# A change to a kernel

A Trainium2 kernel in raw Bass. Each change is traced through the code before it is run; then its result is given, and at the end why.

## The inputs

From the reference program:

~~~python
D_MODEL = 1024
BATCH = 1
SEQ = 128
DEPTH = 2
DEC_BATCH = 1
DEC_SEQ = 256
PAST_LEN = 128
GRID_W = 64
N_EVEN = (DEPTH + 1) // 2
N_ODD = DEPTH // 2
CHUNK = 128
Q_BLOCK = 128
RET_HEADS = 4
RET_DK = 128
RET_DV = 128
ML_HEADS = 4
ML_DK = 128
ML_DV = 128
GQA_HEADS = 8
GQA_KV_HEADS = 2
GQA_HD = 64
DIFF_HEADS = 4
DIFF_DH = 64
ROPE_THETA = 10000.0
PEER_HEADS = 8
N_KEYS = 128
N_EXPERTS = N_KEYS * N_KEYS
PK_DIM = 256
PK_TOPK = 16
PEER_BLOCK = 128
N_MOD = 6
ALPHA = (2 * DEPTH) ** 0.25
BETA = (8 * DEPTH) ** -0.25
LN_EPS = 1e-5
RMS_EPS = 1e-6
EVEN_WIDTHS = (RET_HEADS * RET_DK, RET_HEADS * RET_DK, RET_HEADS * RET_DV, RET_HEADS * RET_DV,
               ML_HEADS * ML_DK, ML_HEADS * ML_DK, ML_HEADS * ML_DV, ML_HEADS * ML_DV, 4 * ML_HEADS)
EVEN_IN = sum(EVEN_WIDTHS)
EVEN_MIX = RET_HEADS * RET_DV + ML_HEADS * ML_DV
ODD_IN = sum(ODD_WIDTHS)
ODD_MIX = GQA_HEADS * GQA_HD + DIFF_HEADS * 2 * DIFF_DH
~~~

The reference program's inputs, by name, type and shape:

~~~text
x_prompt: float32 [1, 128, 1024]
x_sample: float32 [1, 256, 1024]
state_ret: float32 [1, 1, 2, 4, 128, 128]
state_mlstm_C: float32 [1, 1, 2, 4, 128, 128]
state_mlstm_n: float32 [1, 1, 2, 4, 128]
state_mlstm_m: float32 [1, 1, 2, 4]
cache_gqa_k: float32 [1, 1, 128, 2, 64]
cache_gqa_v: float32 [1, 1, 128, 2, 64]
cache_diff_k: float32 [1, 1, 128, 4, 2, 64]
cache_diff_v: float32 [1, 1, 128, 4, 128]
c: float32 [1, 1024]
c_ctx: float32 [1024]
ada_w: float32 [2, 1024, 6144]
ada_b: float32 [2, 6144]
ln_g: float32 [2, 2, 1024]
ln_b: float32 [2, 2, 1024]
even_w_in: float32 [1, 1024, 4112]
even_b_gate: float32 [1, 16]
ret_decay_logit: float32 [1, 2, 4]
ret_gn_g: float32 [1, 512]
ml_gn_g: float32 [1, 512]
even_w_out: float32 [1, 1024, 1024]
odd_w_in: float32 [1, 1024, 2304]
q_norm_g: float32 [1, 64]
k_norm_g: float32 [1, 64]
diff_lambda: float32 [1, 4, 64]
diff_subln_g: float32 [1, 128]
odd_w_out: float32 [1, 1024, 1024]
peer_w_q: float32 [2, 1024, 2048]
peer_sub_keys: float32 [2, 2, 128, 128]
peer_u: float32 [2, 16384, 1024]
peer_v: float32 [2, 16384, 1024]
~~~

## The kernel

This version passes the check below. Parts that the changes do not touch are left out, as marked.

~~~python
from contextlib import ExitStack
import math
import numpy as np
import concourse.bass as bass
from concourse import mybir
from concourse.alu_op_type import AluOpType as ALU
F32 = mybir.dt.float32
F32R = mybir.dt.float32r
BF16 = mybir.dt.bfloat16
F16 = mybir.dt.float16
U32 = mybir.dt.uint32
ACT = mybir.ActivationFunctionType
AX = mybir.AxisListType.X
P = 128
D = 1024
KB = D // P
TT = 3
T = TT * P
DEPTH = 2
N_MOD = 6
H = 4
HW = H * P
GQ_HEADS, KV_HEADS, HD = 8, 2, 64
ROPE_HEADS = 26
PH = 8
TOPK = 16
N_KEYS = 128
CH = 512
# ... lines 29 to 33 left out
ALPHA = (2 * DEPTH) ** 0.25
LN_EPS = 1e-5
# ... lines 36 to 39 left out
COND = (0, 1, 1)
# ... lines 41 to 48 left out
        self.eng, self.sem, self.n = eng, sem, 0
    def mark(self, ins):
        self.n += 1
        ins.then_inc(self.sem, 1)
    def wait(self):
        self.eng.wait_ge(self.sem, self.n)
    def seq(self, ins):
        self.mark(ins)
        self.wait()
def build(nc, I, O):
# ... lines 59 to 68 left out
    def sb(st, name, shape, dt=F32):
        return st.enter_context(nc.sbuf_tensor(unique(name), shape, dt))
    def ps(st, name, shape, dt=F32):
        return st.enter_context(nc.psum_tensor(unique(name), shape, dt))
    def sem(st, name):
        s = nc.alloc_semaphore(unique(name))
        taken_sems.append(s)
        return s
    with top:
        X = sb(top, "X", [P, TT, D])
# ... lines 79 to 83 left out
        GATE = sb(top, "GATE", [P, 2, D])
        LNC = sb(top, "ln_cols", [P, 2, DEPTH * 2, KB])
        FOLD = sb(top, "ln_fold", [P, 2, KB, 2])
# ... lines 87 to 146 left out
                ROW = sb(st, "mod_rows", [P, 2, HALF_COLS])
                PICK = sb(st, "mod_pick", [P, 32])
# ... lines 149 to 184 left out
                    sem(st, n) for n in ("x_turned", "x_taken", "first_mod_made", "ht_made", "h_split"))
# ... lines 186 to 415 left out
                    def high_part(n):
                        act.wait_ge(w_in[n % SLOTS], 16 * (n // SLOTS + 1))
                        if n >= PARTS:
                            act.wait_ge(item_done, items(n - PARTS + 1))
                        act.activation(WH[:, n % PARTS], W[:, n % SLOTS], ACT.Copy).then_inc(w_hi, 1)
# ... lines 421 to 546 left out
                    def low_part(n):
                        dve.wait_ge(w_hi, n + 1)
                        dve.tensor_tensor(WL[:, n % PARTS], W[:, n % SLOTS], WH[:, n % PARTS].bitcast(F32), ALU.subtract).then_inc(w_lo, 1)
# ... lines 550 to 734 left out
        def norm_apply(act, t, S, root_in, root_out, scaled, normed):
            act.wait_ge(root_in, t + 1)
            act.activation(S[2][:, t, 2:3], S[2][:, t, 2:3], ACT.Sqrt).then_inc(root_out, 1)
            act.wait_ge(scaled, t + 1)
            for half in range(2):
                x = X[:, t, half * CH:(half + 1) * CH]
                act.activation(x, x, ACT.Identity, scale=S[2][:, t, 2:3], bias=S[2][:, t, 3:4]).then_inc(normed, 1)
        def turn_tile(pe, PO, t, normed, turned):
            for half in range(2):
                pe.wait_ge(normed, 2 * t + half + 1)
                for kb in range(4):
                    at = (4 * half + kb) * P
                    mm = pe.transpose(PO[:, t, half, kb * P:(kb + 1) * P], X[:, t, at:at + P], ident)
                mm.then_inc(turned, 1)
        def fold_tile(act, PO, HT, t, turned, taken, halves=1):
            c = COND[t]
            for half in range(halves):
                act.wait_ge(turned, 2 * t + half + 1)
                for kb in range(4):
                    ins = act.activation(HT[:, t, 4 * half + kb, :], PO[:, t, half, kb * P:(kb + 1) * P], ACT.Identity,
                                         scale=FOLD[:, 0, 4 * half + kb, c:c + 1], bias=FOLD[:, 1, 4 * half + kb, c:c + 1])
            ins.then_inc(taken, 1)
        def split_tile(dve, v, PO, HT, HH, HL, t, turned, taken):
            at, c = slice(t * P, (t + 1) * P), COND[t]
            dve.wait_ge(turned, 2 * t + 2)
            for kb in range(4, KB):
                v.mark(dve.tensor_scalar(HT[:, t, kb, :], PO[:, t, 1, (kb - 4) * P:(kb - 3) * P], FOLD[:, 0, kb, c:c + 1],
                                         FOLD[:, 1, kb, c:c + 1], ALU.mult, ALU.add))
            v.wait()
# ... lines 764 to 769 stand in the diff
                pool.tensor_tensor(X[:, t, :], X[:, t, :], LN[:, 0, :], ALU.mult).then_inc(step, 1)
                pool.wait_ge(step, t + 1)
                pool.tensor_tensor(X[:, t, :], X[:, t, :], LN[:, 1, :], ALU.add).then_inc(done, 1)
# ... lines 773 to 780 stand in the diff
                ML = nc.alloc_sbuf_tensor_at(unique("mix_lo"), [P, TT, KB, P], F32R, offset=at)[:, :, :, :]
# ... lines 782 to 784 left out
                HS = sb(st, "head_stats", [P, TT * H, 6])
# ... lines 786 to 793 stand in the diff
                                         "taken", "w_hi_ready", "w_lo_ready", "ret_first_done", "ret_done", "f_done"))
# ... lines 795 to 806 left out
                def _(pe):
# ... lines 808 to 823 left out
                    for n in range(2):
# ... lines 825 to 829 left out
                        mm.then_inc((ret_first, ret_done)[n], 1)
                    for t in range(TT):
                        pe.wait_ge(taken, t + 1)
# ... lines 833 to 845 stand in the diff
# ... lines 846 to 848 left out
                        act.activation(high(n, k, 2), W[:, n, k:k + 2, :], ACT.Copy).then_inc(w_hi, 1)
# ... lines 850 to 866 left out
# ... lines 867 to 878 stand in the diff
                    def w_low(p):
                        n, k = PIECES[p]
                        if p >= MADE:
                            dve.wait_ge(w_hi, p - MADE + 1)
# ... lines 883 to 918 left out
# ... lines 919 to 932 stand in the diff
                ML = nc.alloc_sbuf_tensor_at(unique("mix_lo"), [P, TT, KB, P], F32R, offset=at)[:, :, :, :]
                WH = [nc.alloc_sbuf_tensor_at(unique("w_out_hi"), [P, 4, CH], F32R, offset=ROOM + o)[:, :, :] for o in (160256, 168448)]
# ... lines 935 to 946 stand in the diff
# ... lines 947 to 956 left out
                def _(pe):
# ... lines 958 to 974 left out
                    for t in range(TT):
                        for half in range(2):
# ... lines 977 to 985 stand in the diff
                            if t == TT - 1 and k == 3:
                                turn_tile(pe, PF, 0, normed, x_turned)
# ... lines 988 to 993 stand in the diff
                        n, k = divmod(2 * p, KB)
# ... lines 995 to 1001 stand in the diff
                        act.wait_ge(turned, n + 1)
                        act.activation(MH[:, 4 * half:4 * half + 4, t * P:(t + 1) * P],
                                       PT[:, n % 2, :].rearrange("p (k l) -> p k l", k=4), ACT.Copy).then_inc(mix_hi, 1)
# ... lines 1005 to 1015 left out
# ... lines 1016 to 1027 stand in the diff
                    def w_low(p):
                        n, k = divmod(2 * p, KB)
                        dve.wait_ge(w_hi, p + 1)
                        dve.tensor_tensor(low(n, k, 2), W[:, n, k:k + 2, :], high(n, k, 2).bitcast(F32), ALU.subtract).then_inc(w_lo, 1)
# ... lines 1032 to 1048 left out
                    w_low(6)
# ... lines 1050 to 1061 stand in the diff
            def at(self, name, offset, shape, dt=F32):
                n = math.prod(shape[1:]) * (2 if dt in (BF16, F16) else 4)
                assert offset % 32 == 0 and offset + n <= self.size, (name, offset, n, self.size)
                return nc.alloc_sbuf_tensor_at(unique(name), shape, dt, offset=self.base + offset)[(slice(None),) * len(shape)]
        EARLY = 72
        SEL_N = 2 * PH
        TAIL_N, GATE_N, LAST_N = (11, 4, 4, 4), T // 16, 5
        IN_TURN = [2 if h % 6 == 2 else 1 for h in range(GATE_N)]
        assert SEL_N + sum(TAIL_N) + sum(IN_TURN) + LAST_N == EARLY
        def hidden_products(pe, PH_, UH, UL, HH, HL, n, uh, ul, g_done, h_done):
# ... lines 1072 to 1076 left out
            for k in range(KB):
                for part, (u, x) in enumerate(((UH, HH), (UH, HL), (UL, HH))):
                    mm = pe.matmul(PH_[:, b, 0:T], u[:, b, k * P:(k + 1) * P], x[:, k, :],
# ... lines 1080 to 1097 stand in the diff
                    if o < M.wq and o + n > M.wq:
                        o = M.wq + 16384 + 1024
                    if name == "is_digit":
# ... lines 1101 to 1106 stand in the diff
                NT_ = TT * PH * TOPK
                DI = M.at("digits", M.wq, [P, 4, NT_], U32)
# ... lines 1109 to 1119 left out
                (qh, ql, q_done, q_taken, s_done, s_taken, s_used, v_step, e_in, e_out, picked, turned, pk_taken, lr_ready,
                 w_done, w_taken) = (sem(st, n) for n in (
                    "wq_hi_ready", "wq_lo_ready", "q_done", "q_taken", "s_done", "s_taken", "s_used", "v_step", "e_in", "e_out",
                    "picked", "turned", "pick_taken", "one_hots_ready", "w_done", "w_taken"))
                v_gate, ln_in, x_step, x_back, cols_made, gate_rows, gate_taken = (sem(st, n) for n in (
                    "gate_split", "ln_rows_in", "x_step", "x_restored", "gate_cols_made", "gate_rows", "gate_taken"))
                w_out = [sem(st, f"w_stored{n}") for n in range(2)]
                early = ExitStack()
                PQ = ps(early, "q_ps", [P, 2, CH])
                PS = ps(early, "score_ps", [P, CH])
                if ada is not None:
                    PIECES, SLOTS = 4 * ADA_CH, 4
                    AW = M.at("ada_w_ring", M.v0, [P, SLOTS, 4, 256])
                    ROW, PICK = take["mod_rows"], take["mod_pick"]
                    PR = ps(early, "mod_row_ps", [P, 2, CH])
                    PM = ps(early, "mod_ps", [P, N_MOD * KB * 2])
                    aw_in = [sem(st, f"ada_w_in{n}") for n in range(SLOTS)]
                    aw_used, row_done, row_ready, mod_turned, rows_zero, pick_made, mod_made = (sem(st, n) for n in (
# ... lines 1138 to 1198 left out
                @block.tensor
# ... lines 1200 to 1208 stand in the diff
                                               start=(k == 0 and part == 0), stop=(k == KB - 1 and part == 2))
                        mm.then_inc(q_done, 1)
                    def scores(b):
# ... lines 1212 to 1219 left out
                    def mod_piece(m):
                        half, kg = divmod(m, 2)
                        pe.wait_ge(aw_in[m % SLOTS], 16 * (m // SLOTS + 1))
                        g, q = divmod(half, 4)
                        if kg == 0 and q == 0 and g >= 2:
                            pe.wait_ge(row_ready, g - 1)
                        for i in range(4):
# ... lines 1227 to 1236 stand in the diff
                        if t:
# ... lines 1238 to 1252 left out
                    def gate_row(r):
# ... lines 1254 to 1258 left out
                            pe.wait_ge(gate_taken, r)
# ... lines 1260 to 1281 stand in the diff
                            mod_turn(g)
# ... lines 1283 to 1293 left out
                    for h in range(GATE_N):
# ... lines 1295 to 1297 left out
# ... lines 1298 to 1306 stand in the diff
                        act.wait_ge(wq_in[b // 2 % 2], 16 * (b // 4 + 1))
                        if b >= 2:
                            act.wait_ge(q_done, b - 1)
                        act.activation(WQH[:, b % 2], WQ[:, b // 2 % 2, :, b % 2 * P:b % 2 * P + P], ACT.Copy).then_inc(qh, 1)
# ... lines 1311 to 1320 left out
                    def high_part(n):
                        if n % JC == 0:
                            act.wait_ge(u_in[n // JC % 2], 16 * (n // (2 * JC) + 1))
                        act.activation(UH[:, n % 2, :], U[n // JC % 2][:, n % JC, :], ACT.Copy).then_inc(uh, 1)
# ... lines 1325 to 1343 left out
                    def spread_rows(q):
                        act.wait_ge(w_done, q + 1)
                        g, k = divmod(q, 8)
                        if k == 0 and g >= 2:
# ... lines 1348 to 1357 stand in the diff
                            query_high(b + 2)
# ... lines 1359 to 1389 left out
                def _(dve):
# ... lines 1391 to 1395 left out
                    def low_part(n):
                        dve.wait_ge(uh, n + 1)
                        dve.tensor_tensor(UL[:, n % 2, :], U[n // JC % 2][:, n % JC, :], UH[:, n % 2, :].bitcast(F32),
                                          ALU.subtract).then_inc(ul, 1)
# ... lines 1400 to 1478 left out
                    def one_hots(h):
# ... lines 1480 to 1489 left out
                        for part, g in enumerate((G1, G2)):
                            ins = dve.tensor_tensor(pairs(R[:, h % 3, part]), pairs(R[:, h % 3, 1]), each(g), ALU.mult)
# ... lines 1492 to 1494 left out
                    if ada is not None:
# ... lines 1496 to 1503 stand in the diff
# ... lines 1504 to 1543 left out
                    low_part(n + 2)
# ... lines 1545 to 1554 stand in the diff
                            low_part(n)
# ... lines 1556 to 1561 left out
                    while n < EARLY + 2:
# ... lines 1563 to 1569 stand in the diff
                VH, VL = (M.at(n, M.phase + o, [P, 2, D], F32R) for n, o in (("v_hi", 28672), ("v_lo", 36864)))
# ... lines 1571 to 1573 left out
                S = (M.at("ln_tmp", M.phase + 65536, [P, D]), M.at("ln_stats", M.phase + 69632, [P, 2, 6]),
# ... lines 1575 to 1583 left out
                V, W = (V0, V1), (W0, W1)
# ... lines 1585 to 1645 left out
                def _(pe):
                    def hidden(n):
                        hidden_products(pe, PH_, UH, UL, HH, HL, n, uh, ul, g_done, h_done)
                    def outs(o, t):
                        ah, al, vh_, vl_ = (x[:, o % 2] for x in (AH, AL, VH, VL)) if o < LATE else (x[:, o - LATE] for x in (AHX, ALX, VHX, VLX))
                        for c in range(2):
                            for part, (a, x) in enumerate(((ah, vh_), (ah, vl_), (al, vh_))):
# ... lines 1653 to 1659 stand in the diff
                        pe.wait_ge(a_done, o + 1)
# ... lines 1661 to 1687 left out
                    def high_part(n):
                        if n % JC == 0:
                            act.wait_ge(u_in[n // JC % 2], 16 * (n // (2 * JC) + 1))
                        act.activation(UH[:, n % 2, :], U[n // JC % 2][:, n % JC, :], ACT.Copy).then_inc(uh, 1)
# ... lines 1692 to 1752 left out
                def _(dve):
                    v = Steps(dve, v_step)
                    def low_part(n):
                        dve.wait_ge(uh, n + 1)
                        dve.tensor_tensor(UL[:, n % 2, :], U[n // JC % 2][:, n % JC, :], UH[:, n % 2, :].bitcast(F32),
                                          ALU.subtract).then_inc(ul, 1)
# ... lines 1759 to 1805 left out
                    else:
                        x, t = X[:, TT - 1, :], TT - 1
                        dve.wait_ge(row_in, 32)
                        for half in range(2):
                            c = slice(half * CH, (half + 1) * CH)
                            v.seq(dve.scalar_tensor_tensor(x[:, c], x[:, c], S[2][:, t, 0:1], LN[:, 0, c], ALU.subtract, ALU.mult))
                            dve.scalar_tensor_tensor(x[:, c], x[:, c], S[2][:, t, 2:3], LN[:, 1, c], ALU.mult, ALU.add).then_inc(x_last, 1)
                        dve.wait_ge(x_last, 2)
# ... lines 1814 to 1820 stand in the diff
            HL = M.at("h_lo", 24576, [P, KB, T], F32R)
            U = tuple(M.at(f"u_slot{n}", M.u + 16384 * n, [P, JC, KB * P]) for n in range(2))
            WQ = M.at("peer_wq", M.wq, [P, 2, KB, 256])
            KEY = M.at("keys_t", M.wq + 16384, [P, 2, N_KEYS])
            u_in = [sem(st, f"u_in{n}") for n in range(2)]
            wq_in = [sem(st, f"peer_w_in{n}") for n in range(2)]
            key_in = sem(st, "key_in")
# ... lines 1828 to 1839 stand in the diff
                HD = nc.dram_tensor(unique("hidden_early"), [P, EARLY // 4, 4, T], F32).ap()
                hg_out = [sem(st, f"hidden_stored{n}") for n in range(2)]
# ... lines 1842 to 1848 stand in the diff
            with ExitStack() as st:
                SLOTS, PARTS, NW = len(w_in), 2, W[0].shape[-1]
# ... lines 1851 to 1923 left out
                    def high_part(n):
                        act.wait_ge(w_in[n % SLOTS], 16 * (n // SLOTS + 1))
                        act.wait_ge(done, TT * (n - PARTS + 1) - TAKEN)
                        for a in range(0, KB, 4):
                            act.activation(WH[n % PARTS][:, a:a + 4], W[n % SLOTS][:, a:a + 4], ACT.Copy).then_inc(w_hi, 1)
# ... lines 1929 to 1947 left out
                    def low_part(n):
                        for a in range(0, KB, 4):
                            if n >= READY:
                                dve.wait_ge(w_hi, 2 * (n - READY) + a // 4 + 1)
                            dve.tensor_tensor(WL[n % PARTS][:, a:a + 4], W[n % SLOTS][:, a:a + 4], WH[n % PARTS][:, a:a + 4].bitcast(F32),
                                              ALU.subtract).then_inc(w_lo, 1)
# ... lines 1954 to 2004 left out
                QT = sb(st, "q_t", [P, 8, T])
# ... lines 2006 to 2195 left out
        def mlstm(QKT, MVA, MO, MIX, rows, ahead, W, w_in, WH):
            NM, MM, COL, MC, WIN, WOLD = (rows[n] for n in ("m_rows", "run_max", "cols", "m_cols", "w_in", "w_old"))
            with ExitStack() as st:
# ... lines 2199 to 2341 left out
                def _(dve):
# ... lines 2343 to 2362 left out
                    def take_states(h):
                        dve.wait_ge(cu_done, h + 1)
                        dve.tensor_copy(NC[:, :, h, :], PC[:, 0, 0:2 * (P + 1)].rearrange("p (d e) -> p d e", d=2)).then_inc(nc_taken, 1)
                        for d in range(2):
                            ins = dve.scalar_tensor_tensor(CU[:, d, h, :], C0[:, d, h, :], WOLD[:, d, h:h + 1],
# ... lines 2368 to 2409 left out
        with ExitStack() as ev:
            ht_at = -(-nc.sbuf_base // 32) * 32
            HT = sb(ev, "HT", [P, KB, T])
# ... lines 2413 to 2427 left out
            MH = nc.alloc_sbuf_tensor_at(unique("mix_hi"), [P, H, T], F32R, offset=ht_at)[:, :, :]
            OUT_W = 161792
# ... lines 2430 to 2442 left out
            with ExitStack() as pr:
                SLOTS = 2
                HH = sb(pr, "h_hi", [P, KB, T], F32R)
                HL = sb(pr, "h_lo", [P, KB, T], F32R)
# ... lines 2447 to 2449 left out
            MIX = sb(ev, "mix", [P, TT, H, P])
            wo_at = -(-nc.sbuf_base // 32) * 32
            WO = sb(ev, "w_out", [P, 2, KB, CH])
            wo_in = sem(ev, "w_out_in")
# ... lines 2454 to 2461 stand in the diff
        ODD_SPLIT = 122624
# ... lines 2463 to 2466 left out
        with ExitStack() as od:
            MT = sb(od, "mix_hi", [P, KB, T], F32R)
# ... lines 2469 to 2484 left out
            wo_at = -(-nc.sbuf_base // 32) * 32
            WO = sb(od, "w_out", [P, 2, KB, CH])
# ... lines 2487 to 2494 stand in the diff
# ... lines 2495 to 2510 left out
        at = pos[t * P:(t + 1) * P]
# ... lines 2512 to 2582 left out
~~~

## The check

Each version is built for the chip and then run in the instruction-level simulator with its race detector on. The run must end, and the outputs must be finite and agree with the reference within bounds. A version can fail by a data race, a semaphore race, a deadlock, NaN or inf, wrong values, a read of memory that it has not written, or a refusal by the build. The simulator fills memory that was never written with NaN and refuses most reads of bytes that still belong to an earlier tile.

## Change 1, to the kernel above

~~~diff
--- before.py
+++ after.py
@@ -764,6 +764,45 @@
             dve.wait_ge(taken, t + 1)
             v.seq(dve.tensor_copy(HH[:, :, at], HT[:, t, :, :]))
             v.seq(dve.tensor_tensor(HL[:, :, at], HT[:, t, :, :], HH[:, :, at].bitcast(F32), ALU.subtract))
+        def high_tile(act, HT, HH, t, taken, h_hi):
+            act.wait_ge(taken, t + 1)
+            act.activation(HH[:, :, t * P:(t + 1) * P], HT[:, t, :, :], ACT.Copy).then_inc(h_hi, 1)
+        def low_tile(dve, HT, HH, HL, t, h_hi, h_lo):
+            at = slice(t * P, (t + 1) * P)
+            dve.wait_ge(h_hi, t + 1)
+            dve.tensor_tensor(HL[:, :, at], HT[:, t, :, :], HH[:, :, at].bitcast(F32), ALU.subtract).then_inc(h_lo, 1)
+        def front_groups(PQ, PH_, WQH, UH):
+            return ([(PQ[:, b, :], WQH[:, b]) for b in range(2)]
+                    + [(PH_[:, b, :], UH[:, b, :].rearrange("p (k n) -> p k n", k=KB)) for b in range(2)])
+        def first_parts(pe, to, w, h):
+            for k in range(KB):
+                pe.matmul(to[:, 0:T], w[:, k, :], h[:, k, :], start=(k == 0), stop=False, skip_group_check=True)
+        def last_parts(pe, to, w, h, last):
+            for k in range(KB):
+                mm = pe.matmul(to[:, 0:T], w[:, k, :], h[:, k, :], start=False, stop=(last and k == KB - 1), skip_group_check=True)
+            return mm
+        def fold_high_tile(dve, v, PO, HT, HH, t, turned, taken, h_hi):
+            at, c = slice(t * P, (t + 1) * P), COND[t]
+            dve.wait_ge(turned, 2 * t + 2)
+            for kb in range(4, KB):
+                v.mark(dve.tensor_scalar(HT[:, t, kb, :], PO[:, t, 1, (kb - 4) * P:(kb - 3) * P], FOLD[:, 0, kb, c:c + 1],
+                                         FOLD[:, 1, kb, c:c + 1], ALU.mult, ALU.add))
+            v.wait()
+            dve.wait_ge(taken, t + 1)
+            dve.tensor_copy(HH[:, :, at], HT[:, t, :, :]).then_inc(h_hi, 1)
+        def norm_half(dve, v, f, t, half, S):
+            at = slice(half * CH, (half + 1) * CH)
+            x = X[:, t, at]
+            v.seq(dve.tensor_tensor(S[0][:, at], f, GATE[:, COND[t], at], ALU.mult))
+            v.seq(dve.scalar_tensor_tensor(x, x, ALPHA, S[0][:, at], ALU.mult, ALU.add))
+            v.seq(dve.bn_stats(S[1][:, half, :], x))
+        def norm_moments(dve, v, t, S, root_in, root_out, scaled):
+            v.seq(dve.bn_aggr(S[2][:, t, 0:2], S[1][:, :, :].rearrange("p a b -> p (a b)")))
+            dve.tensor_scalar_add(S[2][:, t, 2:3], S[2][:, t, 1:2], LN_EPS).then_inc(root_in, 1)
+            dve.wait_ge(root_out, t + 1)
+            v.seq(dve.reciprocal(S[2][:, t, 2:3], S[2][:, t, 2:3]))
+            dve.tensor_scalar(S[2][:, t, 3:4], S[2][:, t, 0:1], S[2][:, t, 2:3], -1.0, ALU.mult, ALU.mult).then_inc(scaled, 1)
+            dve.wait_ge(scaled, t + 1)
         def restore_x(pool, LN, row_in, step, done):
             pool.wait_ge(row_in, 32)
             for t in range(TT):
@@ -773,8 +812,11 @@
             pool.wait_ge(done, TT)
         def norm_tiles(st):
             return (sb(st, "ln_tmp", [P, D]), sb(st, "ln_stats", [P, 2, 6]), sb(st, "ln_moments", [P, TT, 4]))
-        def out_project_even(MIX, MH, MHR, MLR, WHA, WHB, W, w_at, l, HH, HL, ahead, behind):
+        def out_project_even(MIX, MH, MHR, MLR, WHA, WHB, W, w_at, l, HH, HL, ahead, behind, follow):
+            WQ, wq_in, WQH, U, u_in, UH = follow
             with ExitStack() as st:
+                first_w, h_hi, h_hi_last, h_lo, f_half = (
+                    sem(st, n) for n in ("first_w_ready", "h_hi_ready", "h_hi_last_ready", "h_lo_ready", "f_half_done"))
                 S = norm_tiles(st)
                 at = -(-nc.sbuf_base // 32) * 32
                 HT = sb(st, "next_ht", [P, TT, KB, P])
@@ -786,8 +828,8 @@
                 HM = sb(st, "head_moments", [P, TT * H, 2])
                 HR = sb(st, "head_root", [P, TT * H])
                 assert nc.sbuf_base <= ROOM + 142848
+                PT = ps(st, "mix_t_ps", [P, 2, CH])
                 PF = ps(st, "f_ps", [P, TT, 2, CH])
-                PT = ps(st, "mix_t_ps", [P, 2, CH])
                 normed, x_turned, x_taken, scaled = (sem(st, n) for n in ("normed", "x_turned", "x_taken", "scaled"))
                 (row_in, v_step, root_in, root_out, hr_in, hr_out, mix_ready, turned, mix_hi, taken, w_hi, w_lo, ret_first, ret_done, f_done) = (
                     sem(st, n) for n in ("rows_in", "v_step", "root_in", "root_out", "hr_in", "hr_out", "mix_ready", "turned", "mix_hi_ready",
@@ -833,13 +875,20 @@
                         for n in range(2):
                             for k in range(H, KB):
                                 mm = products(t, n, k)
-                            if t == TT - 1 and n == 0:
-                                turn_tile(pe, PF, 0, normed, x_turned)
+                                if t == TT - 1 and n == 0 and k == H + 1:
+                                    turn_tile(pe, PF, 0, normed, x_turned)
+                            if n == 0:
+                                mm.then_inc(f_half, 1)
                         mm.then_inc(f_done, 1)
                         if t == 0:
                             turn_mix(2)
                     for t in range(1, TT):
                         turn_tile(pe, PF, t, normed, x_turned)
+                    pe.wait_ge(first_w, 4)
+                    pe.wait_ge(h_hi, 2)
+                    pe.wait_ge(h_hi_last, 1)
+                    for to, w in front_groups(PF[:, 0], PT, WQH, UH):
+                        first_parts(pe, to, w, HH)
                 @block.scalar
                 def _(act):
                     def w_high(p):
@@ -867,12 +916,23 @@
                     mix_high(1)
                     head_root(2)
                     mix_high(2)
-                    for t in range(TT - 1):
-                        norm_apply(act, t, S, root_in, root_out, scaled, normed)
-                    for t in range(TT - 1):
-                        fold_tile(act, PF, HT, t, x_turned, x_taken)
-                    norm_apply(act, TT - 1, S, root_in, root_out, scaled, normed)
-                    fold_tile(act, PF, HT, TT - 1, x_turned, x_taken)
+                    act.wait_ge(ret_done, 1)
+                    act.wait_ge(wq_in[0], 16)
+                    for b in range(2):
+                        act.activation(WQH[:, b], WQ[:, 0, :, b * P:(b + 1) * P], ACT.Copy).then_inc(first_w, 1)
+                    act.wait_ge(u_in[0], 16)
+                    for b in range(2):
+                        act.activation(UH[:, b, :], U[0][:, b, :], ACT.Copy).then_inc(first_w, 1)
+                    norm_apply(act, 0, S, root_in, root_out, scaled, normed)
+                    fold_tile(act, PF, HT, 0, x_turned, x_taken, 2)
+                    norm_apply(act, 1, S, root_in, root_out, scaled, normed)
+                    high_tile(act, HT, HH, 0, x_taken, h_hi)
+                    fold_tile(act, PF, HT, 1, x_turned, x_taken, 2)
+                    norm_apply(act, 2, S, root_in, root_out, scaled, normed)
+                    high_tile(act, HT, HH, 1, x_taken, h_hi)
+                    fold_tile(act, PF, HT, 2, x_turned, x_taken)
+                    act.wait_ge(h_hi, 2)
+                    act.wait_ge(first_w, 4)
                 @block.vector
                 def _(dve):
                     v = Steps(dve, v_step)
@@ -919,14 +979,22 @@
                     fold_norm(dve, v, l, 3, 2 * l)
                     mix_low(2)
                     for t in range(TT):
-                        dve.wait_ge(f_done, t + 1)
-                        norm_tile(dve, v, PF[:, t].rearrange("p a n -> p (a n)"), t, S, root_in, root_out, scaled)
-                        if t == 1:
-                            split_tile(dve, v, PF, HT, HH, HL, 0, x_turned, x_taken)
-                    for t in range(1, TT):
-                        split_tile(dve, v, PF, HT, HH, HL, t, x_turned, x_taken)
-        def out_project_split(MIX, MH, W, w_at, w_in, l, HH, HL, ahead, behind):
+                        for half in range(2):
+                            dve.wait_ge((f_half, f_done)[half], t + 1)
+                            norm_half(dve, v, PF[:, t, half, :], t, half, S)
+                        norm_moments(dve, v, t, S, root_in, root_out, scaled)
+                    low_tile(dve, HT, HH, HL, 0, h_hi, h_lo)
+                    fold_high_tile(dve, v, PF, HT, HH, TT - 1, x_turned, x_taken, h_hi_last)
+                    low_tile(dve, HT, HH, HL, 1, h_hi, h_lo)
+                    at = slice((TT - 1) * P, TT * P)
+                    dve.wait_ge(h_hi_last, 1)
+                    dve.tensor_tensor(HL[:, :, at], HT[:, TT - 1, :, :], HH[:, :, at].bitcast(F32), ALU.subtract).then_inc(h_lo, 1)
+                    dve.wait_ge(h_lo, TT)
+        def out_project_split(MIX, MH, W, w_at, w_in, l, HH, HL, ahead, behind, follow):
+            WQ, wq_in, WQH, U, u_in, UH = follow
             with ExitStack() as st:
+                first_w, h_hi, h_hi_last, h_lo, f_half = (
+                    sem(st, n) for n in ("first_w_ready", "h_hi_ready", "h_hi_last_ready", "h_lo_ready", "f_half_done"))
                 S = norm_tiles(st)
                 at = -(-nc.sbuf_base // 32) * 32
                 HT = sb(st, "next_ht", [P, TT, KB, P])
@@ -935,12 +1003,12 @@
                 WH.append(sb(st, "w_out_hi", [P, 4, CH], F32R)[:, :, :])
                 WL = nc.alloc_sbuf_tensor_at(unique("w_out_lo"), [P, 2, KB, CH], F32R, offset=w_at)[:, :, :, :]
                 assert at >= ROOM + 111104 and nc.sbuf_base <= ROOM + 142848
+                PT = ps(st, "mix_t_ps", [P, 2, CH])
                 PF = ps(st, "f_ps", [P, TT, 2, CH])
-                PT = ps(st, "mix_t_ps", [P, 2, CH])
                 normed, x_turned, x_taken, scaled = (sem(st, n) for n in ("normed", "x_turned", "x_taken", "scaled"))
-                (v_step, root_in, root_out, turned, mix_hi, taken, w_hi, w_lo, first_done, f_done) = (
+                (v_step, root_in, root_out, turned, mix_hi, taken, w_hi, w_lo, f_done) = (
                     sem(st, n) for n in ("v_step", "root_in", "root_out", "turned", "mix_hi_ready", "taken", "w_hi_ready", "w_lo_ready",
-                                         "first_done", "f_done"))
+                                         "f_done"))
                 block = st.enter_context(nc.Block())
                 PIECES = 2 * KB // 2
                 def low(n, k, size=1):
@@ -977,9 +1045,10 @@
                             pe.wait_ge(taken, 2 * t + half + 1)
                             for k in range(4 * half, 4 * half + 4):
                                 mm = products(t, 0, k)
+                            if half == 1:
+                                mm.then_inc(f_half, 1)
                             if t + 1 < TT:
                                 turn_mix(2 * t + 2 + half)
-                    mm.then_inc(first_done, 1)
                     for t in range(TT):
                         for k in range(KB):
                             mm = products(t, 1, k)
@@ -988,6 +1057,11 @@
                         mm.then_inc(f_done, 1)
                     for t in range(1, TT):
                         turn_tile(pe, PF, t, normed, x_turned)
+                    pe.wait_ge(first_w, 4)
+                    pe.wait_ge(h_hi, 2)
+                    pe.wait_ge(h_hi_last, 1)
+                    for to, w in front_groups(PF[:, 0], PT, WQH, UH):
+                        first_parts(pe, to, w, HH)
                 @block.scalar
                 def _(act):
                     def w_high(p):
@@ -995,7 +1069,7 @@
                         if p == 0:
                             act.wait_ge(w_in, 32)
                         if p == 6:
-                            act.wait_ge(first_done, 1)
+                            act.wait_ge(f_half, TT)
                         act.activation(high(n, k, 2), W[:, n, k:k + 2, :], ACT.Copy).then_inc(w_hi, 1)
                     def mix_high(n):
                         t, half = divmod(n, 2)
@@ -1016,12 +1090,22 @@
                     mix_high(5)
                     w_high(6)
                     w_high(7)
-                    for t in range(TT - 1):
-                        norm_apply(act, t, S, root_in, root_out, scaled, normed)
-                    for t in range(TT - 1):
-                        fold_tile(act, PF, HT, t, x_turned, x_taken)
-                    norm_apply(act, TT - 1, S, root_in, root_out, scaled, normed)
-                    fold_tile(act, PF, HT, TT - 1, x_turned, x_taken)
+                    act.wait_ge(wq_in[0], 16)
+                    for b in range(2):
+                        act.activation(WQH[:, b], WQ[:, 0, :, b * P:(b + 1) * P], ACT.Copy).then_inc(first_w, 1)
+                    act.wait_ge(u_in[0], 16)
+                    for b in range(2):
+                        act.activation(UH[:, b, :], U[0][:, b, :], ACT.Copy).then_inc(first_w, 1)
+                    norm_apply(act, 0, S, root_in, root_out, scaled, normed)
+                    fold_tile(act, PF, HT, 0, x_turned, x_taken, 2)
+                    norm_apply(act, 1, S, root_in, root_out, scaled, normed)
+                    high_tile(act, HT, HH, 0, x_taken, h_hi)
+                    fold_tile(act, PF, HT, 1, x_turned, x_taken, 2)
+                    norm_apply(act, 2, S, root_in, root_out, scaled, normed)
+                    high_tile(act, HT, HH, 1, x_taken, h_hi)
+                    fold_tile(act, PF, HT, 2, x_turned, x_taken)
+                    act.wait_ge(h_hi, 2)
+                    act.wait_ge(first_w, 4)
                 @block.vector
                 def _(dve):
                     v = Steps(dve, v_step)
@@ -1050,12 +1134,17 @@
                     w_low(7)
                     fold_norm(dve, v, l, 3, 2 * l)
                     for t in range(TT):
-                        dve.wait_ge(f_done, t + 1)
-                        norm_tile(dve, v, PF[:, t].rearrange("p a n -> p (a n)"), t, S, root_in, root_out, scaled)
-                        if t == 1:
-                            split_tile(dve, v, PF, HT, HH, HL, 0, x_turned, x_taken)
-                    for t in range(1, TT):
-                        split_tile(dve, v, PF, HT, HH, HL, t, x_turned, x_taken)
+                        for half in range(2):
+                            dve.wait_ge((f_half, f_done)[half], t + 1)
+                            norm_half(dve, v, PF[:, t, half, :], t, half, S)
+                        norm_moments(dve, v, t, S, root_in, root_out, scaled)
+                    low_tile(dve, HT, HH, HL, 0, h_hi, h_lo)
+                    fold_high_tile(dve, v, PF, HT, HH, TT - 1, x_turned, x_taken, h_hi_last)
+                    low_tile(dve, HT, HH, HL, 1, h_hi, h_lo)
+                    at = slice((TT - 1) * P, TT * P)
+                    dve.wait_ge(h_hi_last, 1)
+                    dve.tensor_tensor(HL[:, :, at], HT[:, TT - 1, :, :], HH[:, :, at].bitcast(F32), ALU.subtract).then_inc(h_lo, 1)
+                    dve.wait_ge(h_lo, TT)
         class Map:
             def __init__(self, base, size):
                 self.base, self.size = base, size
@@ -1080,18 +1169,17 @@
                                    start=(k == 0 and part == 0), stop=(k == KB - 1 and part == 2))
             mm.then_inc(h_done, 1)
         def peer_front(l, M, shared, ada):
-            (HH, HL, U, UH, UL, HG, V0, W0, PH_, HD, u_in, uh, ul, h_done, g_done, v0_in, w0_in, WQ, KEY, wq_in, key_in, hg_out) = shared
+            (HH, HL, U, UH, UL, HG, V0, W0, PH_, HD, u_in, uh, ul, h_done, g_done, v0_in, w0_in, WQ, KEY, wq_in, key_in, hg_out, WQH) = shared
             with ExitStack() as st:
-                WQH, WQL = (M.at(n, M.phase + o, [P, 2, KB, P], F32R) for n, o in (("wq_hi", 0), ("wq_lo", 8192)))
-                o = M.phase + 16384
+                WQL = M.at("wq_lo", M.phase, [P, 2, KB, P], F32R)
+                o = M.phase + 8192
                 take = {}
-                for name, shape, dt in (("q_t", [P, 2, T], F32), ("scores", [P, 2, TT, N_KEYS], F32), ("scores_rest", [P, TT, N_KEYS], F32),
+                for name, shape, dt in (("mod_rows", [P, 2, 256], F32), ("mod_pick", [P, 32], F32), ("q_t", [P, 2, T], F32), ("scores", [P, 2, TT, N_KEYS], F32), ("scores_rest", [P, TT, N_KEYS], F32),
                                         ("key_top", [P, TT, SEL_N, TOPK], F32), ("key_at", [P, TT, SEL_N, TOPK], U32),
                                         ("key_at_b", [P, TT, SEL_N, TOPK], BF16), ("cand", [P, TT, 112], F32), ("cand_rest", [P, TT, 112], F32),
                                         ("top_v", [P, TT, PH, TOPK], F32), ("top_at", [P, TT, PH, TOPK], U32),
                                         ("is_digit", [P, PH * TOPK, TOPK], BF16), ("picked", [P, TT, 3, PH * TOPK], F32),
-                                        ("gate_sum", [P, TT * PH], F32), ("iota_16", [P, TOPK], BF16), ("mod_rows", [P, 2, 256], F32),
-                                        ("mod_pick", [P, 32], F32)):
+                                        ("gate_sum", [P, TT * PH], F32), ("iota_16", [P, TOPK], BF16)):
                     if name.startswith("mod") and ada is None:
                         continue
                     n = -(-math.prod(shape[1:]) * (2 if dt in (BF16, F16) else 4) // 32) * 32
@@ -1101,6 +1189,7 @@
                         LN = M.at("ln_rows", o, [P, 2, D])
                     take[name] = M.at(name, o, shape, dt)
                     o += n
+                    assert o <= M.wq_hi
                 (QT, S, SR, V, IX, IB, CA, CB, TV, TP, EQ, GS, SUM, IO) = (take[n] for n in (
                     "q_t", "scores", "scores_rest", "key_top", "key_at", "key_at_b", "cand", "cand_rest", "top_v", "top_at",
                     "is_digit", "picked", "gate_sum", "iota_16"))
@@ -1200,9 +1289,13 @@
                 def _(pe):
                     def query(b):
                         pe.wait_ge(qh, b + 1)
+                        if b < 2:
+                            last_parts(pe, PQ[:, b, :], WQH[:, b], HL, False)
+                            pe.wait_ge(ql, b + 1)
+                            last_parts(pe, PQ[:, b, :], WQL[:, b], HH, True).then_inc(q_done, 1)
+                            return
                         pe.wait_ge(ql, b + 1)
-                        if b >= 2:
-                            pe.wait_ge(q_taken, b - 1)
+                        pe.wait_ge(q_taken, b - 1)
                         for k in range(KB):
                             for part, (w, x) in enumerate(((WQH, HH), (WQH, HL), (WQL, HH))):
                                 mm = pe.matmul(PQ[:, b % 2, 0:T], w[:, b % 2, k, :], x[:, k, :],
@@ -1227,10 +1320,18 @@
                             mm = pe.matmul(PR[32 * i:32 * i + 8, g % 2, 0:256], cond_slot(4 * kg + i, q), AW[:, m % SLOTS, i, :],
                                            start=(kg == 0 and q == 0), stop=(kg == 1 and q == 3))
                         mm.then_inc(aw_used, 1)
+                    def mod_pieces(b):
+                        for m in range(3 * b, 3 * b + 3):
+                            mod_piece(m)
                     def mod_turn(g):
                         pe.wait_ge(row_ready, g + 1)
                         part_columns(pe, PM, ROW, PICK, g % 2, g, mod_turned)
                     def hidden(n):
+                        if n < 2:
+                            last_parts(pe, PH_[:, n, :], UH[:, n, :].rearrange("p (k n) -> p k n", k=KB), HL, False)
+                            pe.wait_ge(ul, n + 1)
+                            last_parts(pe, PH_[:, n, :], UL[:, n, :].rearrange("p (k n) -> p k n", k=KB), HH, True).then_inc(h_done, 1)
+                            return
                         hidden_products(pe, PH_, UH, UL, HH, HL, n, uh, ul, g_done, h_done)
                     def picks(t):
                         pe.wait_ge(picked, t + 1)
@@ -1260,22 +1361,19 @@
                         for kb in range(4):
                             mm = pe.matmul(PT[:, kb * P:(kb + 1) * P], COLS[:, 4 * half + kb, c, :], ident, start=True, stop=True)
                         mm.then_inc(gate_rows, 1)
-                    if ada is not None:
-                        pe.wait_ge(rows_zero, 2)
-                        pe.wait_ge(pick_made, 1)
                     for b in range(SEL_N):
                         query(b)
                         if ada is not None:
-                            mod_piece(3 * b)
+                            if b == 0:
+                                pe.wait_ge(rows_zero, 2)
+                                pe.wait_ge(pick_made, 1)
+                            mod_pieces(b)
                         if b:
                             scores(b - 1)
                         if ada is not None:
-                            mod_piece(3 * b + 1)
                             for g in range(parts_by(b - 2) if b >= 2 else 0, parts_by(b - 1) if b else 0):
                                 mod_turn(g)
                         hidden(b)
-                        if ada is not None:
-                            mod_piece(3 * b + 2)
                     scores(SEL_N - 1)
                     if ada is not None:
                         for g in range(parts_by(SEL_N - 2), N_MOD):
@@ -1298,9 +1396,10 @@
                         for _ in range(IN_TURN[h]):
                             hidden(n)
                             n += 1
-                    for _ in range(LAST_N):
+                    for _ in range(LAST_N + 1):
                         hidden(n)
                         n += 1
+                    assert n == EARLY + 1
                 @block.scalar
                 def _(act):
                     def query_high(b):
@@ -1348,10 +1447,8 @@
                             act.wait_ge(w_out[g % 2], 16 * (g // 2))
                         act.activation(WS[:, g % 2, :, 4 * k:4 * k + 4], PW[:, q % 4, :].rearrange("p (t j) -> p j t", t=4),
                                        ACT.Copy, scale=1.0 / GATE_UNIT).then_inc(w_taken, 1)
-                    query_high(0)
-                    query_high(1)
-                    high_part(0)
-                    high_part(1)
+                    act.sem_inc(qh, 2)
+                    act.sem_inc(uh, 2)
                     for b in range(SEL_N):
                         query_rows(b)
                         if b + 2 < SEL_N:
@@ -1496,8 +1593,8 @@
                         for n in range(2):
                             dve.memset(PR[:, n, :], 0.0).then_inc(rows_zero, 1)
                         dve.tensor_reduce(PICK[:, :], ident.rearrange("p (j c) -> p c j", j=4), AX, ALU.add).then_inc(pick_made, 1)
+                    low_part(0)
                     query_low(1)
-                    low_part(0)
                     v.mark(dve.tensor_copy(IO[:, :], iota[:, 0:TOPK]))
                     for b in range(SEL_N):
                         low_part(b + 1)
@@ -1545,10 +1642,10 @@
                     split_gate(1)
                     low_part(n + 3)
                     split_gate(2)
+                    one_hots(0)
                     low_part(n + 4)
                     n += 5
                     assert n == SEL_N + sum(TAIL_N) + 1
-                    one_hots(0)
                     one_hots(1)
                     for h in range(GATE_N):
                         if n < EARLY + 2:
@@ -1563,7 +1660,7 @@
                         low_part(n)
                         n += 1
         def peer_experts(l, M, shared, out, behind, follow):
-            (HH, HL, U, UH, UL, HG, V0, W0, PH_, HD, u_in, uh, ul, h_done, g_done, v0_in, w0_in, WQ, KEY, wq_in, key_in, hg_out) = shared
+            (HH, HL, U, UH, UL, HG, V0, W0, PH_, HD, u_in, uh, ul, h_done, g_done, v0_in, w0_in, WQ, KEY, wq_in, key_in, hg_out, WQH) = shared
             with ExitStack() as st:
                 V1 = M.at("v_slot1", M.phase + 6144, [P, JC, D])
                 W1 = M.at("w_ring1", M.phase + 22528, [P, T // TG, JC * TG])
@@ -1653,7 +1750,6 @@
                                 mm = pe.matmul(PO[:, t, c, :], a[:, t * P:(t + 1) * P], x[:, c * CH:(c + 1) * CH],
                                                start=(o == 0 and part == 0), stop=(o == N_KEYS - 1 and part == 2), skip_group_check=True)
                         return mm
-                    hidden(EARLY)
                     for o in range(LATE):
                         if BLOCKS[o + 1] >= EARLY:
                             hidden(BLOCKS[o + 1])
@@ -1814,7 +1910,7 @@
         def peer_buffers(l):
             M = Map(ROOM, nc.sbuf_usable_end - ROOM)
             M.u, M.picks, M.v0, M.phase = 36864, 86016, 93696, 110080
-            M.wq = M.phase + 32768
+            M.wq, M.wq_hi = M.phase + 32768, 169984
             st = ExitStack()
             HG = M.at("hidden_ring", 0, [P, 2, 4, T])
             HH = M.at("h_hi", 12288, [P, KB, T], F32R)
@@ -1828,12 +1924,13 @@
             wq = lambda r: (WQ[:, r], I["peer_w_q"][l, 0][:, :, r * 256:r * 256 + 256], wq_in[r])
             u = lambda c: (U[c].rearrange("p j n -> p (j n)"), I["peer_u"][l, c].rearrange("p j k i -> p (j k i)"), u_in[c])
             key = (KEY[:, :, :], I["peer_keys"][l], key_in)
-            return M, HH, HL, U, HG, WQ, KEY, u_in, wq_in, key_in, wq, u, key
+            WQH = M.at("wq_hi", M.wq_hi, [P, 2, KB, P], F32R)
+            UH = M.at("u_hi", M.u + 32768, [P, 2, KB * P], F32R)
+            return M, HH, HL, U, HG, WQ, KEY, u_in, wq_in, key_in, WQH, UH, wq, u, key
         def peer(l, buffers, out=None, behind=(), follow=None):
             with ExitStack() as st:
-                M, HH, HL, U, HG, WQ, KEY, u_in, wq_in, key_in = buffers[:10]
+                M, HH, HL, U, HG, WQ, KEY, u_in, wq_in, key_in, WQH, UH = buffers[:12]
                 arena = sb(st, "peer_memory", [P, (nc.sbuf_bytes_remaining // 32 * 32 - 64) // 4])
-                UH = M.at("u_hi", M.u + 32768, [P, 2, KB * P], F32R)
                 UL = M.at("u_lo", M.u + 40960, [P, 2, KB * P], F32R)
                 V0 = M.at("v_slot0", M.v0, [P, JC, D])
                 W0 = M.at("w_ring0", M.phase, [P, T // TG, JC * TG])
@@ -1842,7 +1939,7 @@
                 uh, ul, h_done, g_done, v0_in, w0_in = (sem(st, n) for n in (
                     "uh_ready", "ul_ready", "h_done", "g_done", "v_in0", "w_in0"))
                 PH_ = ps(st, "hidden_ps", [P, 2, CH])
-                shared = (HH, HL, U, UH, UL, HG, V0, W0, PH_, HD, u_in, uh, ul, h_done, g_done, v0_in, w0_in, WQ, KEY, wq_in, key_in, hg_out)
+                shared = (HH, HL, U, UH, UL, HG, V0, W0, PH_, HD, u_in, uh, ul, h_done, g_done, v0_in, w0_in, WQ, KEY, wq_in, key_in, hg_out, WQH)
                 peer_front(l, M, shared, 1 if l == 0 else None)
                 peer_experts(l, M, shared, out, behind, follow)
         def odd_project(HH, HL, W, w_in, WH, WL, Z, GS, LN, COLS, ctx):
@@ -2454,8 +2551,9 @@
             mlstm(QKT, MVA, MO, MIX, rows, [(WO[:, n], I["even_w_out"][n], wo_in) for n in range(2)], WO, wo_in, WHA)
             renew_semaphores(wo_in)
             bufs = peer_buffers(0)
-            M, HH, HL, U, HG, WQ, KEY, u_in, wq_in, key_in, wq, u, key = bufs
-            out_project_even(MIX, MH, MHR, MLR, WHA, WHB, WO, wo_at, 0, HH, HL, [wq(0), key, u(1), wq(1)], [u(0)])
+            M, HH, HL, U, HG, WQ, KEY, u_in, wq_in, key_in, WQH, UH, wq, u, key = bufs
+            out_project_even(MIX, MH, MHR, MLR, WHA, WHB, WO, wo_at, 0, HH, HL, [wq(0), key, u(1), wq(1)], [u(0)],
+                             (WQ, wq_in, WQH, U, u_in, UH))
         OW = [nc.alloc_sbuf_tensor_at(unique("odd_w_slot"), [P, KB, 384], F32, offset=ROOM + o)[:, :, :] for o in (77824, 93696)]
         ow_in = [sem(top, f"odd_w_in{n}") for n in range(2)]
         next_h = tuple(nc.alloc_sbuf_tensor_at(unique(n), [P, KB, T], F32R, offset=ROOM + o)[:, :, :] for n, o in (("h_hi", 12288), ("h_lo", 24576)))
@@ -2487,8 +2585,9 @@
             wo_in = sem(od, "w_out_in")
             attend(Z, GS, MIX, ctx, [(WO[:, n], I["odd_w_out"][n], wo_in) for n in range(2)])
             bufs = peer_buffers(1)
-            M, HH, HL, U, HG, WQ, KEY, u_in, wq_in, key_in, wq, u, key = bufs
-            out_project_split(MIX, MT, WO, wo_at, wo_in, 1, HH, HL, [wq(0), key, u(0), wq(1)], [u(1)])
+            M, HH, HL, U, HG, WQ, KEY, u_in, wq_in, key_in, WQH, UH, wq, u, key = bufs
+            out_project_split(MIX, MT, WO, wo_at, wo_in, 1, HH, HL, [wq(0), key, u(0), wq(1)], [u(1)],
+                              (WQ, wq_in, WQH, U, u_in, UH))
         peer(1, bufs, O["y"])
 def constants():
     c = np.zeros((P, C_ALL), np.float32)
~~~

### Trace

1. Hunks in order.
- 764: new helpers `high_tile`, `low_tile`, `front_groups`, `first_parts`, `last_parts`, `fold_high_tile`, `norm_half`, `norm_moments`.
- 773/786: even projection takes `follow`; five semaphores; `PT` (2 banks) now precedes `PF` (6 banks).
- 833/867/919: even PE, ACT and DVE reordered; tile 0 is turned after k == H+1 of t=2, n=0; `WQH`, `UH` and HH-only products are made here.
- 935–1050: the same in the split projection; `first_done` becomes `f_half`.
- 1080/1101: front's map; `WQL` at phase, `WQH` at 169984, `mod_rows` and `mod_pick` first.
- 1200–1298: `query`, `hidden`, `mod_pieces` order, one more `hidden` in the front.
- 1348–1563: `sem_inc` replaces four ACT products; `low_part(0)` and `one_hots(0)` move.
- 1653–2494: `hidden(EARLY)` leaves the experts; buffers are passed on.

2. Do the PSUM handles meet? Old handles: `PT` takes banks 0–1, `PF[:,0]` 2–3, `PF[:,1]` 4–5, `PF[:,2]` 6–7. In `peer`, `PH_` is allocated first (0–1), then `PQ` (2–3). `front_groups(PF[:, 0], PT, ...)` maps PQ to PF[:,0] and PH_ to PT. All eight banks were in use, so no lower PSUM allocation shifts one side. The banks agree; the reordering of `PT` and `PF` is what makes them agree.

3. Is accumulation kept over the two blocks? `start=(k == 0)` clears the bank's bits, and 8 matmuls write columns 0:384. `last_parts` uses `start=False` and so adds where the bits are set. Between them nothing printed writes banks 0–3: PS, PR and PM lie above. The Trainium skill's PSUM page says the bits belong to physical PSUM and only TensorE changes them, so a new handle keeps the partial sum. HH·W, HL·W and HH·WL are each added once; `stop` comes only on the last.

4. First banks free before `first_parts`? PE waits `h_hi >= 2`. ACT increments it after `fold_tile(...,0,...,2)` and `fold_tile(...,1,...,2)`, which read both halves. DVE's reads of PF[:,0] precede `scaled`, hence `normed`, hence `x_turned`. PT's last readers precede the products that wait on `taken`. Ordered.

5. Readiness of HH: tiles 0 and 1 by `h_hi` 1, 2 from ACT; tile 2 by `h_hi_last` from DVE. One semaphore per engine, so no count mixes two sources. `first_w` reaches 4 from ACT alone.

6. Projection schedule by hand. DVE t=0: `f_half` 1, half 0; `f_done` 1, half 1; `root_in` 1. ACT `norm_apply(0)` gives `normed` 2. PE at t=2, n=0, k=5 issues tile 0's turn; `x_turned` becomes 2. ACT folds tile 0 (`x_taken` 1), then norms tile 1. DVE at t=1 waits `root_out` 2, which ACT gives after that fold. PE meanwhile needs only mix and weight pieces, made before DVE enters the loop. t=2: `f_half` 3, `f_done` 3; turns 1 and 2 need `normed` 4 and 6. No cycle is found in these lines.

7. Same-bank meetings: DVE reads PF[:,t,0] after `f_half` while PE writes PF[:,t,1], another bank. For tile 2 ACT reads half 0 (`halves=1`) and DVE half 1, after `turned` 6. `HT` has disjoint kb ranges there, and DVE waits `taken` 3 before copying. DVE's own writes are closed by `v.wait()`.

8. Does the extra wait on `u_in[0]` hang the even block? u(0) is in `behind`. If its issue needed the last products, PE would stand in turn 0 for ever. The issuing lines are left out. The printed lines establish no such dependence; ACT's added `ret_done` wait is met before the t loop.

9. WQH in the split block: 169984..178176 overlaps the old `w_out_hi` at 168448..176640. Is PE still reading it? Four 4-k groups are held in three buffers, and p=6 waits for the n=0 products, now `act.wait_ge(f_half, TT)`. f_half reaches 3 only after t=2, n=0, k=7. With group 3 returning to the first buffer (a reading that fits the three-buffer reuse and its wait), the second buffer's PE readers, and through `w_lo` its DVE readers, are finished.

10. UH at 36864+32768 = 69632..77824 in the split block. `at >= ROOM+111104` puts `w_out` no lower than about 74112, so UH may touch its n=0 half, 16384 bytes long. That half's reads finished by f_half = 3, and mix transposes precede those products. In the even block ACT first passes `mix_high(2)` and `ret_done`. OUT_W + 8192 = 169984 suggests that WQH replaces one whole even high buffer; which piece it holds is in left-out lines.

11. Front map in bytes, l=0: start 118272; mod_rows 120320; mod_pick 120448; q_t 123520; scores 126592; rest 128128; key_top 131200; key_at 134272; key_at_b 135808; cand 137152; cand_rest 138496; top_v 140032; top_at 141568. is_digit would pass 142848 and jumps to 160256, ending 164352; picked 168960; gate_sum 169056; iota 169088, under 169984. LN is 160256..168448 and covers is_digit and part of picked, as it did relative to them before. For l=1, top_at ends 139392 and is_digit again jumps. WQH's end, 178176, is below the experts' stats at 179712, which already fit.

12. `sem_inc(qh, 2)` and `uh`: sequencer increments do not mark completion, per the skill. Here ACT already waited `first_w >= 4` in the earlier block, so the WQH and UH writes had finished. DVE reads of WQ and U rest on ACT's earlier DMA waits and that chain.

13. Reuse: `query_high(2)` waits `q_done` 1, posted by query(0)'s final matmul; PE completes in order, so `first_parts` is finished too. Query 2 waits `q_taken` 1; 0 and 1 need none.

14. `mod_pieces`: b=0 gives m 0–2, b=5 gives 15–17, b=15 gives 45–47. m=16 waits `row_ready` 1, for group 0, complete at m=7 in b=2. m=32 waits 3, for group 2 complete at m=23 in b=7; m=40 waits 4, for m=31 in b=10. The waited groups end at least two iterations earlier. `rows_zero` and `pick_made` are still awaited before piece 0, and PE's query(0) needs only `query_low(0)`, which DVE issues first.

15. Tail: hidden now runs 0..72; `assert n == EARLY + 1`. DVE's `while n < EARLY + 2` supplies low parts through 73. The experts drop the same product, so h_done remains in order. `one_hots(0)` now precedes low_part(39); PE's tail blocks end at hidden(38), and nothing printed makes it depend on 39. Operands are the same F32R kinds on the same engines.

16. No printed line gives a failure. The riskiest new access is the early WQH/UH write over projection memory; `act.wait_ge(f_half, TT)` and `act.wait_ge(ret_done, 1)` close it. Remaining doubt lies in the left-out even DMA issue and buffer assignment. The forecast is a pass.

Verdict before the run: it passes the check (chance of passing: 72 in 100).

### Result

The version read memory that it had not written, or went out of bounds.

~~~text
RuntimeError: Attempt to read data for psum tensor q_ps_1 (id: 12) accessed memory that's potentially conflicting with
  - f_ps_1 (line 72, 
~~~

## Trying a fix

Step 3 is wrong in holding that a new handle keeps the partial sum. `first_parts` writes the banks as `f_ps_1`. The `start=False` matmuls of `last_parts` read them for the add as `q_ps_1`, id 12, and the simulator refuses bytes written through another tensor. Line 72 heads `f_ps_1`'s entry, which is cut there. `hidden_ps` over `mix_t_ps` has the same slip. One tensor per pair is needed.

~~~diff
--- before.py
+++ after.py
@@ -814,5 +814,5 @@
             return (sb(st, "ln_tmp", [P, D]), sb(st, "ln_stats", [P, 2, 6]), sb(st, "ln_moments", [P, TT, 4]))
         def out_project_even(MIX, MH, MHR, MLR, WHA, WHB, W, w_at, l, HH, HL, ahead, behind, follow):
-            WQ, wq_in, WQH, U, u_in, UH = follow
+            WQ, wq_in, WQH, U, u_in, UH, PT, PF = follow
             with ExitStack() as st:
                 first_w, h_hi, h_hi_last, h_lo, f_half = (
@@ -829,6 +829,4 @@
                 HR = sb(st, "head_root", [P, TT * H])
                 assert nc.sbuf_base <= ROOM + 142848
-                PT = ps(st, "mix_t_ps", [P, 2, CH])
-                PF = ps(st, "f_ps", [P, TT, 2, CH])
                 normed, x_turned, x_taken, scaled = (sem(st, n) for n in ("normed", "x_turned", "x_taken", "scaled"))
                 (row_in, v_step, root_in, root_out, hr_in, hr_out, mix_ready, turned, mix_hi, taken, w_hi, w_lo, ret_first, ret_done, f_done) = (
@@ -992,5 +990,5 @@
                     dve.wait_ge(h_lo, TT)
         def out_project_split(MIX, MH, W, w_at, w_in, l, HH, HL, ahead, behind, follow):
-            WQ, wq_in, WQH, U, u_in, UH = follow
+            WQ, wq_in, WQH, U, u_in, UH, PT, PF = follow
             with ExitStack() as st:
                 first_w, h_hi, h_hi_last, h_lo, f_half = (
@@ -1004,6 +1002,4 @@
                 WL = nc.alloc_sbuf_tensor_at(unique("w_out_lo"), [P, 2, KB, CH], F32R, offset=w_at)[:, :, :, :]
                 assert at >= ROOM + 111104 and nc.sbuf_base <= ROOM + 142848
-                PT = ps(st, "mix_t_ps", [P, 2, CH])
-                PF = ps(st, "f_ps", [P, TT, 2, CH])
                 normed, x_turned, x_taken, scaled = (sem(st, n) for n in ("normed", "x_turned", "x_taken", "scaled"))
                 (v_step, root_in, root_out, turned, mix_hi, taken, w_hi, w_lo, f_done) = (
@@ -1169,5 +1165,5 @@
                                    start=(k == 0 and part == 0), stop=(k == KB - 1 and part == 2))
             mm.then_inc(h_done, 1)
-        def peer_front(l, M, shared, ada):
+        def peer_front(l, M, shared, ada, early, PF):
             (HH, HL, U, UH, UL, HG, V0, W0, PH_, HD, u_in, uh, ul, h_done, g_done, v0_in, w0_in, WQ, KEY, wq_in, key_in, hg_out, WQH) = shared
             with ExitStack() as st:
@@ -1214,13 +1210,12 @@
                     "gate_split", "ln_rows_in", "x_step", "x_restored", "gate_cols_made", "gate_rows", "gate_taken"))
                 w_out = [sem(st, f"w_stored{n}") for n in range(2)]
-                early = ExitStack()
-                PQ = ps(early, "q_ps", [P, 2, CH])
-                PS = ps(early, "score_ps", [P, CH])
+                PQ = PF[:, 0]
+                PS = PF[:, 1, 0, :]
                 if ada is not None:
                     PIECES, SLOTS = 4 * ADA_CH, 4
                     AW = M.at("ada_w_ring", M.v0, [P, SLOTS, 4, 256])
                     ROW, PICK = take["mod_rows"], take["mod_pick"]
-                    PR = ps(early, "mod_row_ps", [P, 2, CH])
-                    PM = ps(early, "mod_ps", [P, N_MOD * KB * 2])
+                    PR = PF[:, 2]
+                    PM = PF[:, 1, 1, 0:N_MOD * KB * 2]
                     aw_in = [sem(st, f"ada_w_in{n}") for n in range(SLOTS)]
                     aw_used, row_done, row_ready, mod_turned, rows_zero, pick_made, mod_made = (sem(st, n) for n in (
@@ -1927,8 +1922,12 @@
             WQH = M.at("wq_hi", M.wq_hi, [P, 2, KB, P], F32R)
             UH = M.at("u_hi", M.u + 32768, [P, 2, KB * P], F32R)
-            return M, HH, HL, U, HG, WQ, KEY, u_in, wq_in, key_in, WQH, UH, wq, u, key
+            hold, early = ExitStack(), ExitStack()
+            PH_ = ps(hold, "hidden_ps", [P, 2, CH])
+            PF = ps(early, "f_ps", [P, TT, 2, CH])
+            return M, HH, HL, U, HG, WQ, KEY, u_in, wq_in, key_in, WQH, UH, hold, early, PH_, PF, wq, u, key
         def peer(l, buffers, out=None, behind=(), follow=None):
             with ExitStack() as st:
-                M, HH, HL, U, HG, WQ, KEY, u_in, wq_in, key_in, WQH, UH = buffers[:12]
+                M, HH, HL, U, HG, WQ, KEY, u_in, wq_in, key_in, WQH, UH, hold, early, PH_, PF = buffers[:16]
+                st.enter_context(hold)
                 arena = sb(st, "peer_memory", [P, (nc.sbuf_bytes_remaining // 32 * 32 - 64) // 4])
                 UL = M.at("u_lo", M.u + 40960, [P, 2, KB * P], F32R)
@@ -1939,7 +1938,6 @@
                 uh, ul, h_done, g_done, v0_in, w0_in = (sem(st, n) for n in (
                     "uh_ready", "ul_ready", "h_done", "g_done", "v_in0", "w_in0"))
-                PH_ = ps(st, "hidden_ps", [P, 2, CH])
                 shared = (HH, HL, U, UH, UL, HG, V0, W0, PH_, HD, u_in, uh, ul, h_done, g_done, v0_in, w0_in, WQ, KEY, wq_in, key_in, hg_out, WQH)
-                peer_front(l, M, shared, 1 if l == 0 else None)
+                peer_front(l, M, shared, 1 if l == 0 else None, early, PF)
                 peer_experts(l, M, shared, out, behind, follow)
         def odd_project(HH, HL, W, w_in, WH, WL, Z, GS, LN, COLS, ctx):
@@ -2552,7 +2550,7 @@
             renew_semaphores(wo_in)
             bufs = peer_buffers(0)
-            M, HH, HL, U, HG, WQ, KEY, u_in, wq_in, key_in, WQH, UH, wq, u, key = bufs
+            M, HH, HL, U, HG, WQ, KEY, u_in, wq_in, key_in, WQH, UH, hold, early, PH_, PF, wq, u, key = bufs
             out_project_even(MIX, MH, MHR, MLR, WHA, WHB, WO, wo_at, 0, HH, HL, [wq(0), key, u(1), wq(1)], [u(0)],
-                             (WQ, wq_in, WQH, U, u_in, UH))
+                             (WQ, wq_in, WQH, U, u_in, UH, PH_, PF))
         OW = [nc.alloc_sbuf_tensor_at(unique("odd_w_slot"), [P, KB, 384], F32, offset=ROOM + o)[:, :, :] for o in (77824, 93696)]
         ow_in = [sem(top, f"odd_w_in{n}") for n in range(2)]
@@ -2586,7 +2584,7 @@
             attend(Z, GS, MIX, ctx, [(WO[:, n], I["odd_w_out"][n], wo_in) for n in range(2)])
             bufs = peer_buffers(1)
-            M, HH, HL, U, HG, WQ, KEY, u_in, wq_in, key_in, WQH, UH, wq, u, key = bufs
+            M, HH, HL, U, HG, WQ, KEY, u_in, wq_in, key_in, WQH, UH, hold, early, PH_, PF, wq, u, key = bufs
             out_project_split(MIX, MT, WO, wo_at, wo_in, 1, HH, HL, [wq(0), key, u(0), wq(1)], [u(1)],
-                              (WQ, wq_in, WQH, U, u_in, UH))
+                              (WQ, wq_in, WQH, U, u_in, UH, PH_, PF))
         peer(1, bufs, O["y"])
 def constants():
~~~

The same `PF` and `PH_` are now used from the first partial products to the last, so the adds read bytes of their own tensor. The front's `PQ`, `PS`, `PR` and `PM` need six banks, exactly those of `PF`, and `PH_` fills the other two. The risks are another left-out allocation under `early`, its left-out release, and PSUM that outlives the projection's SBUF scope. A later fault may also have been hidden, but a pass is more likely. Chance of passing: 70 in 100.

The patched version passed the check.

The run confirms that one PSUM tensor across the handover satisfies the check; the patched version was not run on a chip. The patch only quiets the check: the sums added are the same, and no overlap is lost. The try's first sentence goes too far: the bytes of the partial sum stay in the bank under a new handle, and what step 3 missed is that the simulator refuses to read them through it. `PR` and `PM` change banks. The forecast's "exactly those of `PF`" holds for l=0; at l=1 `PQ` and `PS` use three. `PS`, `PR` and `PM` lose ownership checks against `f_ps`. The `PH_` hunk was not run alone.

## Why change 1 failed

The deciding rule is the check's own: it refuses most reads of bytes that still belong to an earlier tile, and a matmul with `start=False` on set bits reads them for its add. Before the change the first access through `PQ` or `PH_` had `start=(k == 0 and part == 0)`, a write.

By the Trainium skill's PSUM page, the written-bits belong to physical PSUM and aliasing tensors share them. On that rule only the checker objects; no chip run shows it.

The trace in hindsight. Step 3 reached the handover and said that "only TensorE changes them, so a new handle keeps the partial sum". That is the chip's rule for the bits. It was taken as the simulator's rule too, without testing the check's own sentence that it "refuses most reads of bytes that still belong to an earlier tile".

Step 2 had worked out that `PQ` lies on `PF[:,0]` and `PH_` on `PT`, and took matching banks as enough. The two allocations under other names and the `start=False` of `last_parts` were printed, so the refusal could be found by reading.

Step 16 ranked the early SBUF writes of WQH and UH as the riskiest access. The riskiest was the PSUM handover. Its sentence "No printed line gives a failure" is false for the same reason. The byte sums of step 11 and the piece counts of step 14 hold on recount.

To carry over. When an accumulation starts in one PSUM tensor and is continued with `start=False` after a new allocation over the same banks, check that both parts go through the same tensor. Matching addresses satisfy the physical written-bits but not this simulator's ownership check. The same check meets most other reads through a new tensor of bytes that were last written through an earlier one.
